# A change to a kernel

A Trainium2 kernel in raw Bass. Each change is traced through the code before it is run; then its result is given, and at the end why.

## The inputs

From the reference program:

~~~python
D_MODEL = 1024
BATCH = 1
SEQ = 256
DEPTH = 2
GRID_W = 64
CTX_LEN = 256
N_SUB = 3
D_FF = 2816
NA_HEADS = 8
NA_HEAD_DIM = 64
NA_KH = 8
NA_KW = 16
ML_HEADS = 4
ML_HEAD_DIM = 128
ML_CHUNK = 128
ROPE_THETA = 10000.0
SG_CHUNK = 128
SG_WIDTH = 2048
SG_GROUPS = 8
NA_WIDTH = NA_HEADS * NA_HEAD_DIM
ML_WIDTH = ML_HEADS * ML_HEAD_DIM
MIX_WIDTH = NA_WIDTH + ML_WIDTH
N_GATES = 4 * ML_HEADS
P_EVEN = 3 * NA_WIDTH + 4 * ML_WIDTH + N_GATES
SPLITS = (NA_WIDTH, 2 * NA_WIDTH, 3 * NA_WIDTH, 3 * NA_WIDTH + ML_WIDTH, 3 * NA_WIDTH + 2 * ML_WIDTH,
          3 * NA_WIDTH + 3 * ML_WIDTH, 3 * NA_WIDTH + 4 * ML_WIDTH)
N_EVEN = (DEPTH + 1) // 2
N_ODD = DEPTH // 2
EPS = 1e-6
HEAD_DIM = 64
BLOCK = 128
A_HEADS = 8
A_KV_HEADS = 2
WINDOW = 128
B_HEADS = 8
FOX_BIAS_INIT = 3.0
C_HEADS = 8
IDX_HEADS = 4
IDX_DIM = 64
DSA_TOPK_MAX = 256
D_HEADS = 8
MLA_Q_RANK = 256
MLA_KV_RANK = 128
MLA_NOPE = 64
MLA_ROPE = 32
MLA_V = 64
N_EXPERTS = 16
N_GROUPS = 4
TOPK_GROUPS = 1
def setup_inputs(seed=0):
    out = dict(first_inputs(seed))
    for name, value in second_inputs(seed + 1).items():
        if name != "x":
            out[name + "_2"] = value
    return out
def setup_inputs(seed=0):
    import zlib
    import numpy as np
    out = dict(_drawn_inputs(seed))
    spreads = {}
    factors = {'na_rpb': 8.0,
     'ml_head_g': 4.599,
     'sg_ln_g': 4.643,
     'sg_ln_b': 8.0,
     'even_b_f_2': 64.0,
     'even_sinks_2': 5.742,
     'odd_q_norm_2': 8.0,
     'odd_kv_norm_2': 8.0}
    for name, (base, spread) in spreads.items():
        noise = np.random.default_rng([zlib.crc32(name.encode()), seed]).standard_normal(out[name].shape)
        drawn = base * np.exp(spread * noise) if base else spread * noise
        out[name] = jnp.asarray(drawn.astype(out[name].dtype))
    for name, factor in factors.items():
        out[name] = (out[name] * factor).astype(out[name].dtype)
    return out
~~~

## The kernel

This version passes the check below. Parts that the changes do not touch are left out, as marked.

~~~python
from contextlib import ExitStack, nullcontext
import numpy as np
import concourse.bass as bass
from concourse import mybir
F32 = mybir.dt.float32
F32R = mybir.dt.float32r
I32 = mybir.dt.int32
ALU = mybir.AluOpType
ACT = mybir.ActivationFunctionType
AX = mybir.AxisListType
P = 128
D = 1024
KC = 8
T = 256
# ... lines 15 to 23 left out
class Signal:
    def __init__(self, sem, step=1):
        self.sem, self.step, self.count, self.at = sem, step, 0, {}
    def __call__(self, *key):
        self.count += self.step
        self.at[key] = self.count
        return self.sem, self.step
    def mark(self, *key):
        self.at[key] = self.count
# ... lines 33 to 35 left out
    def then_inc(self, sem, n):
        return self
# ... lines 38 to 49 left out
class Lane:
    def __init__(self, e):
        self.e, self.heard, self.counting = e, {}, isinstance(e, Counting)
    def wait_ge(self, signal, *key):
        n = signal.count if not key else signal.at.get(key, 0) if self.counting else signal.at[key]
        if self.heard.get(signal, 0) < n:
            self.heard[signal] = n
            self.e.wait_ge(signal.sem, n)
# ... lines 58 to 74 left out
def program(nc, dram):
    ctx = ExitStack()
    def signal(name, step=1):
        return Signal(ctx.enter_context(nc.semaphore(name)), step)
    def sb(where, name, shape, dt=F32):
        return where.enter_context(nc.sbuf_tensor(name, shape, dt))
    result = signal("s_result")
    act_out = signal("s_act_out")
    dve_out = signal("s_dve_out")
    pool_out = signal("s_pool_out")
# ... lines 85 to 93 left out
    banks = [ctx.enter_context(nc.psum_tensor(f"bank{i}", [P, 512], F32)) for i in range(8)]
    bank_of = {}
# ... lines 96 to 98 left out
    X = sb(ctx, "X", [P, KC, 2 * T])
# ... lines 100 to 108 left out
    ones = sb(ctx, "ones", [P, P])
# ... lines 110 to 154 left out
    with ExitStack() as mx:
# ... lines 156 to 168 left out
        with ExitStack() as ph:
# ... lines 170 to 173 left out
            ml.cs = const(ph, "mlcs", [P, 2, T])
# ... lines 175 to 204 left out
    with ExitStack() as ph:
# ... lines 206 to 216 left out
        sg.one = sb(ph, "sgone", [P, P], F32R)
# ... lines 218 to 242 left out
    moes = []
    def moe_room(l):
        q = Room()
        moes.append(q)
        with ExitStack() as ph:
# ... lines 248 to 252 left out
            q.gs = sb(ph, f"gs{l}", [P, 4, 8])
            q.top = sb(ph, f"top{l}", [P, 2, 8])
            q.sm = sb(ph, f"sm{l}", [P, 8, 2])
            q.tri = const(ph, f"tri{l}", [P, P], dram["tri"])
            q.iota = const(ph, f"iota{l}", [P, T], dram["iota"].partition_broadcast(P))
            q.rank = sb(ph, f"rank{l}", [P, 2, 4])
            q.most = sb(ph, f"most{l}", [1, 1])
            q.flag = sb(ph, f"flag{l}", [1, 1], I32)
# ... lines 261 to 266 left out
            q.H = sb(ph, f"mH{l}", [P, 2, 512])
            q.s = sb(ph, f"ms{l}", [P, 2, 512])
            q.HH = sb(ph, f"HH{l}", [P, 2, 4, T], F32R)
            q.HL = sb(ph, f"HL{l}", [P, 2, 4, T], F32R)
            q.wg = sb(ph, f"wg{l}", [P, KC, 16])
            q.wb = sb(ph, f"wb{l}", [P, KC, 16])
            q.st = sb(ph, f"mst{l}", [P, 2, 3, 6])
# ... lines 274 to 279 stand in the diff
    od = Room()
    with ExitStack() as mx:
        od.Y = sb(mx, "Y3", [P, 2, D])
        od.qc = sb(mx, "o_qc", [P, 8, T])
        od.kc = sb(mx, "o_kc", [P, T])
        od.qi = sb(mx, "o_qi", [P, 4, T])
        od.ki = sb(mx, "o_ki", [P, T])
# ... lines 287 to 311 left out
    od.qz, od.qr = X[:, :, T:2 * T], od.cq[:, 0:2, :]
# ... lines 313 to 343 left out
    def tensor_program(e):
# ... lines 345 to 348 left out
        def mm(out, lhsT, rhs, start, stop):
            return e.matmul(out, lhsT, rhs, start=start, stop=stop, skip_group_check=True)
        def claim(b, key, by, *drained):
            if b in st.drain:
                w.wait_ge(*st.drain[b])
            st.drain[b] = (by, *drained)
            bank_of[key] = b
            return banks[b]
        def bank(key, by, *drained):
# ... lines 358 to 360 left out
            return claim((st.turn - 1) % 8, key, by, *drained)
        def fill(n, cols=T):
# ... lines 363 to 367 left out
            w.wait_ge(dve_out, "ones")
            out = banks[b][:, 0:cols].rearrange("p (a b) -> p a b", b=P)
            for _ in range(n):
                mm(out, ones[:], ones[:].unsqueeze(1).to_broadcast([P, cols // P, P]), True, True)
# ... lines 372 to 411 left out
        def square_sum(nm, n, k):
            if k == 0:
                st.ssq = bank(("ssq", nm), dve_out, "mean", nm)
                st.kept.add(bank_of["ssq", nm])
                w.wait_ge(dve_out, "ones")
            deep = sq4 if n == T else sq
            w.wait_ge(act_out, "square", nm, k)
            mm(st.ssq[:, 0:n], ones[:], deep[:, k % (1024 // n), :], k == 0, k == KC - 1).then_inc(*result("ssq", nm, k))
        def last_square(nm):
            b = bank(("ssq", nm), dve_out, "mean", nm)
            w.wait_ge(dve_out, "run", nm, KC - 2)
            mm(b[:, 0:T], ones[:], sq4[:, (KC - 2) % 4, :], True, False)
            w.wait_ge(act_out, "square", nm, KC - 1)
            mm(b[:, 0:T], ones[:], sq4[:, (KC - 1) % 4, :], False, True).then_inc(*result("ssq", nm, KC - 1))
# ... lines 426 to 434 left out
        def token_square(nm, k):
            if k == 0:
                st.ssq = bank(("ssq", nm), dve_out, "mean", nm)
                st.kept.add(bank_of["ssq", nm])
                w.wait_ge(dve_out, "ones")
            w.wait_ge(act_out, "square", nm, k)
            for c in range(4):
                ins = mm(st.ssq[:, c:c + 1], sq[:, k % 2, P * c:P * c + P], ones[:, 0:1], k == 0 and c == 0, k == KC - 1)
# ... lines 443 to 445 left out
        def last_token_square(nm):
            b = bank(("ssq", nm), dve_out, "mean", nm)
            for k in (KC - 2, KC - 1):
                w.wait_ge(*((dve_out, "run", nm, k) if k < KC - 1 else (act_out, "square", nm, k)))
                for c in range(4):
                    ins = mm(b[:, c:c + 1], sq[:, k % 2, P * c:P * c + P], ones[:, 0:1], k == KC - 2 and c == 0, k == KC - 1)
            ins.then_inc(*result("ssq", nm, KC - 1))
        def token_roots(nm, by, *drained):
            b = bank(("roots", nm), by, *drained)
            w.wait_ge(dve_out, "diag", nm)
            mm(b[:], ones[:], rs[:], True, True).then_inc(*result("roots", nm))
        def first_mods():
            rows = [bank(("row", i), act_out, "held", i) for i in range(3)]
            for k in range(KC):
                w.wait_ge(first_in[k], 0)
                w.wait_ge(act_out, "silu c")
                for i, b in enumerate(rows):
# ... lines 463 to 470 left out
            for who in range(2):
                w.wait_ge(dve_out, "macc0", KC - 1, who)
                for m in range(4):
                    mm(b[:, 2 * (12 + m) + who:2 * (12 + m) + who + 1], acc0[:, who, P * m:P * m + P], ones[:, 0:1], True, True)
# ... lines 475 to 479 left out
        def first_pair(u, l, j, n, nw):
            pair = [bank(("fin", u, 0, 0), act_out, "silu", u, 0), bank(("fin", u, 0, 1), dve_out, "f", u, 0)]
            for k in range(KC):
                w.wait_ge(dve_out, *h_of(0, nw, k))
                for c, b in enumerate(pair):
# ... lines 485 to 487 left out
        def ffn(u, nm):
            f = ffns[u]
            l, j, n, nw = f.l, f.j, f.n, len(f.terms)
            for half, nf in enumerate(f.parts):
# ... lines 492 to 517 left out
        def attention(name, units, a, logits, values, pv_banks):
            for u in range(len(units) + 4):
                if u < len(units):
                    kd, qb, h = units[u]
                    b = claim(u % 2, ("logit", name, u), act_out, "exp", name, u)
                    logits(u, kd, qb, h, b).then_inc(*result("logit", name, u))
                v = u - 2
                if 0 <= v < len(units):
                    kd, qb, h = units[v]
                    b = claim(2 + v % 2, ("turned", name, v), act_out, "ET", name, v)
# ... lines 528 to 532 left out
                if 0 <= v:
                    kd, qb, h = units[v]
                    b = banks[pv_banks[v // 8 % len(pv_banks)]]
                    if v % 8 == 0:
                        claim(pv_banks[v // 8 % len(pv_banks)], ("pv", name, v // 8), dve_out, "y", name, v // 8)
# ... lines 538 to 554 left out
        def out_banks(out):
            for d in range(0, 6, 2):
                claim(5 + d // 2, (out, d), dve_out, out, d + 1)
# ... lines 558 to 585 left out
        def sum_of(i, *x):
            b = bank(("sum", i), dve_out, "centred", i)
            w.wait_ge(dve_out, "run x", i, KC - 3)
            mm(b[:, 0:T], ones[:], sq4[:, (KC - 3) % 2, :], True, False)
            for k in (KC - 2, KC - 1):
                w.wait_ge(dve_out, *x, k)
                ins = mm(b[:, 0:T], ones[:], X[:, k, 0:T], False, k == KC - 1)
            ins.then_inc(*result("sum", i))
        def layer_norm(i):
            square_sums(7 + i, T)
# ... lines 596 to 601 stand in the diff
                for s_ in range(2):
                    claim((5 if d == 4 else 0) + s_, ("xt", l, s_, i), act_out, "xt", l, s_, i)
            w.wait_ge(dve_out, f"wo{l}", d)
# ... lines 605 to 626 stand in the diff
            bs = [bank(("naq", m), dve_out, "naq", m) for m in range(4)]
            for k in range(KC):
                w.wait_ge(dve_out, *h_of(1, 1, k))
                for m, b in enumerate(bs):
                    wmm(("min", m, k), b[:, 0:T], hh[:, k, 0:T], hl[:, k, 0:T], k == 0, k == KC - 1, "naq", m)
            st.kept.remove(bank_of["roots", 1])
            project_tok("min", 8, 512, 4, h, act_out, "nav")
            def logits(u, kd, qb, hd, b):
                w.wait_ge(dve_out, "nak", hd // 2)
                w.wait_ge(pool_out, "na zero")
# ... lines 637 to 664 left out
            for d in range(2):
                for ch in range(4):
                    for kind, R in enumerate((ml.CR, ml.AR, ml.ER)[0:3 if ch < 2 else 2]):
# ... lines 668 to 688 left out
            w.wait_ge(dve_out, "va ones")
# ... lines 690 to 697 left out
            for n, u in enumerate(pairs):
# ... lines 699 to 750 left out
        def gating_mixer():
# ... lines 752 to 762 left out
            def gating(m):
# ... lines 764 to 767 left out
                w.wait_ge(act_out, "sg one")
                w.wait_ge(dve_out, "sg bias")
                for t, first in ((sg.bh, True), (sg.bl, False)):
                    mm(b[:, 0:T].rearrange("p (q t) -> p q t", q=2), sg.one[:], t[:, P * g:P * g + P].unsqueeze(1).to_broadcast([P, 2, P]),
# ... lines 772 to 804 left out
        def even_mixer():
            def h(k):
                return ("zl", 6, k)
            def logits(u, kd, qb, hd, b):
                n = P * (qb + 1)
                if kd == "sw":
                    w.wait_ge(pool_out, "ev zero")
# ... lines 812 to 862 left out
            for d in range(6):
                part(d, where(d), 0, 4)
                attend(1)
                if d == 4:
                    turned(2, claim(3, ("turn", "ev", 2), dve_out, "turn l", "ev", 2))
# ... lines 868 to 871 left out
            ends = [claim(d - 6, ("wo0", d), dve_out, "wo0", d)[:, 0:T] for d in (6, 7)]
# ... lines 873 to 881 left out
            turned(3, bank(("turn", "ev", 3), dve_out, "turn l", "ev", 3))
            result.mark("even phase")
            part(7, ends[1], 4, 6)
            for d in range(KC):
                part(d, where(d) if d < 6 else ends[d - 6], 6, KC)
                if d == 1:
                    token_banks(0)
# ... lines 889 to 896 stand in the diff
                n = P * (qb + 1)
                for hd in range(4):
                    b = bank(("idx", qb, hd), act_out, "idx", qb, hd)
                    w.wait_ge(pool_out, "od zero")
                    w.wait_ge(act_out, "oqi", 1)
                    mm(b[:, 0:n], od.qi[:, hd, P * qb:P * qb + P], od.ki[:, 0:n], True, True).then_inc(*result("idx", qb, hd))
                    yield
# ... lines 904 to 908 left out
        def odd_mixer():
            def h(k):
                return ("sp", 8, k)
            def root_sum():
                b = bank(("ossq",), dve_out, "omean")
                for lo, n in ((0, 2), (2, 1)):
                    for k in range(lo, lo + n):
                        w.wait_ge(act_out, "osq", k)
                        ins = mm(b[:, P * lo:P * lo + T], ones[:], od.lsq[:, k, :], k == lo, k == lo + n - 1)
# ... lines 918 to 969 left out
            def logits(u, kd, qb, hd, b):
                n = P * (qb + 1)
                q = slice(P * qb, P * qb + P)
                if kd == "la":
                    w.wait_ge(act_out, "ukvk", hd // 2)
                    w.wait_ge(act_out, "uq", hd // 2)
                    w.wait_ge(pool_out, "qr placed")
# ... lines 977 to 1007 left out
            ends = [claim(d - 6, ("wo1", d), dve_out, "wo1", d)[:, 0:T] for d in (6, 7)]
# ... lines 1009 to 1016 left out
                turned(i, bank(("turn", "od", i), dve_out, "turn l", "od", i))
            result.mark("odd phase")
            part(7, ends[1], 6, 8)
            for d in range(KC):
                part(d, where(d) if d < 6 else ends[d - 6], 0, 4)
                if d == 1:
                    token_banks(1)
# ... lines 1024 to 1042 stand in the diff
                for d in ds:
                    b = claim(b0 + d % 2, ("scat", l, g, d), dve_out, "moe x", l, g, d)
                    w.wait_ge(act_out, "PT", l, g)
                    w.wait_ge(dve_out, "YL", l, g, d // 4)
                    for s_ in range(S):
                        o = slice(T * s_, T * s_ + T)
                        mm(b[:, 0:T], q.YH[:, s_, P * d:P * d + P], q.PT[:, o], s_ == 0, False)
                        ins = mm(b[:, 0:T], q.YL[:, s_, P * d:P * d + P], q.PT[:, o], False, s_ == S - 1)
                    ins.then_inc(*result("scat", l, g, d))
            def gather(g, n, ds):
                w.wait_ge(act_out, "xt", l, 1, 2)
                w.wait_ge(dve_out, "pm", l, g)
                for d in ds:
                    b = claim(d % 2, ("xe", l, g, d), act_out, "xe t", l, g, d)
# ... lines 1057 to 1059 left out
            def gates(g, n):
                b = claim(3, ("ge", l, g), dve_out, "ge", l, g)
# ... lines 1062 to 1066 left out
            def places(g, n):
                b = claim(2, ("pt", l, g), act_out, "PT", l, g)
# ... lines 1069 to 1072 left out
            def group(g, n):
# ... lines 1074 to 1080 left out
                def gate(x):
                    bs = (x % 2,) if S == 1 else (0, 1)
                    for b in bs:
                        claim(b, ("gate", l, g, x, b), act_out, "silu m", l, g, x)
                    product(x, 0, bs, "moe a", l, g, x)
                def up(x):
                    bs = (2, 3)[0:S]
                    for b in bs:
                        claim(b, ("up", l, g, x, b), dve_out, "mH", l, g, x)
                    product(x, 1, bs, "moe b", l, g, x)
                def turn_h(x):
                    bs = (3,) if S == 1 else (2, 3)
                    for b in bs:
                        claim(b, ("turn h", l, g, x, b), dve_out, "HL", l, g, x)
# ... lines 1095 to 1099 left out
                def down(x, *cs):
                    for c in cs:
                        for half in range(2):
                            bs = (4 + half, 6 + half)[0:S]
                            if x == 0 and c == 0:
                                for b in bs:
                                    claim(b, ("down", l, g, b), dve_out, "YL", l, g, half)
# ... lines 1107 to 1115 left out
                if g == 0:
                    b = claim(6, ("spread", l), act_out, "spread", l)
                    w.wait_ge(dve_out, "diag", 7 + 2 * l)
                    mm(b[:], ones[:], rs[:], True, True).then_inc(*result("spread", l))
# ... lines 1120 to 1133 left out
                result.mark("h read", "moe", l, g)
# ... lines 1135 to 1150 left out
            def groups(n):
# ... lines 1152 to 1166 left out
                sum_of(2 * l + 1, "moe x", l, 3)
                st.kept.difference_update((2, 3))
                result.mark("moe", l)
                layer_norm(2 * l + 1)
            w.wait_ge(dve_out, "flag", l)
            was = (result.count, dict(w.heard), dict(st.drain), st.tile, len(order), st.turn)
            with e.If(e.value_load(q.flag[0:1, 0:1], min_val=0, max_val=1) == 0):
                groups(P)
            now, heard = result.count, w.heard
            result.count, w.heard, st.drain, st.tile, st.turn = was[0], dict(was[1]), dict(was[2]), was[3], was[5]
# ... lines 1177 to 1179 left out
            assert result.count == now
# ... lines 1181 to 1193 left out
        moe(0)
        odd_mixer()
        moe(1)
        assert st.tile % TILES == 0, st.tile
    def scalar_program(e):
# ... lines 1199 to 1223 left out
        def sqrt_table(*key):
            w.wait_ge(dve_out, "ones")
            act(warm[:], ones[:, 0:1], ACT.Sqrt, key=("warm", *key))
        def square(nm, n, k, *x):
# ... lines 1228 to 1237 left out
            e.activation((sq4 if n == T else sq)[:, k % deep, :], X[:, k, 0:n], ACT.Square).then_inc(*act_out("square", nm, k))
# ... lines 1239 to 1244 left out
        def fold(nm, k, *x):
# ... lines 1246 to 1250 left out
            e.activation(hh[:, k, o:o + T], X[:, k, 0:T], ACT.Copy, scale=g[:, k:k + 1]).then_inc(*act_out("zh", nm, k))
# ... lines 1252 to 1282 left out
        def ffn(u, nm):
            f = ffns[u]
            n = f.n
            for half, nf in enumerate(f.parts):
# ... lines 1287 to 1350 left out
        def mixer0():
# ... lines 1352 to 1402 left out
            for h in range(4):
                w.wait_ge(result, "kt", h)
                act(X[:, h // 2::2, T + P * (h % 2):T + P * (h % 2) + P],
# ... lines 1406 to 1411 left out
            for kind, R in enumerate((ml.MR, ml.WR)):
                e.activation(hh[0:4, 4:8, P * kind:P * kind + P].rearrange("p (d c) t -> p d c t", d=2),
                             R[:, :, 0:T].rearrange("p d (c t) -> p d c t", c=2), ACT.Copy).then_inc(*act_out("row parts", kind))
            def scaled_keys(n, unit):
# ... lines 1416 to 1423 left out
                e.activation(ml.KS[:, n % 3, :], X[:, 2 * ch + h // 2, o:o + P], ACT.Copy,
                             scale=ml.CC[:, col + 4:col + 5]).then_inc(*act_out("ks", n))
            for n, unit in enumerate(pairs):
# ... lines 1427 to 1470 left out
        def gating_mixer():
# ... lines 1472 to 1482 left out
            for n in range(4):
                taken(4 * KC)
                w.wait_ge(result, "sgv", n)
                if n == 0:
                    w.wait_ge(const_in["sgbs"], 0)
                    w.wait_ge(pool_out, "sg zero")
                    e.activation(sg.bh[0:1, :], sg.bs[:], ACT.Copy).then_inc(*act_out("sg bias"))
                    e.activation(sg.one[0:1, :], ones[0:1, :], ACT.Copy).then_inc(*act_out("sg one"))
# ... lines 1491 to 1528 left out
        def scaled_parts(nm, bias, parts, h_free=()):
            for k in range(KC):
                if bias is not None:
                    w.wait_ge(dve_out, "scaled", nm, k)
                    e.activation(X[:, k, 0:T], X[:, k, 0:T], ACT.Identity, bias=bias[:, k:k + 1]).then_inc(*act_out("ln x", nm, k))
                if parts:
# ... lines 1535 to 1537 left out
                    e.activation(hh[:, k, 0:T], X[:, k, 0:T], ACT.Copy).then_inc(*act_out("sp", nm, k))
# ... lines 1539 to 1543 left out
        def even_mixer():
# ... lines 1545 to 1555 left out
            w.wait_ge(pool_out, "cum zero")
# ... lines 1557 to 1609 left out
        def odd_mixer():
            w.wait_ge(dve_out, "moe", 0)
            w.wait_ge(result, "moe", 0)
            def root():
                w.wait_ge(dve_out, "omean")
                e.activation(rs[:], rs[:], ACT.Sqrt).then_inc(*act_out("oroot"))
                w.wait_ge(dve_out, "ones")
                act(warm[:], ones[:, 0:1], ACT.Exp, key=("warm", "od"))
# ... lines 1618 to 1693 left out
        def moe(l, *before):
            q = moes[l]
# ... lines 1696 to 1702 left out
            e.activation(q.R[0][:], q.lg[:], ACT.Sigmoid).then_inc(*act_out("aff", l))
            w.wait_ge(dve_out, "mean rs", l)
            w.wait_ge(result, "xt", l, KC - 1)
            w.wait_ge(dve_out, "stats", l, 2)
            for i in range(3):
                d0, d1 = TOKEN_PIECES[i]
                for s_ in range(2):
                    e.activation(q.Xt[:, s_, P * d0:P * d1], banks[bank_of["xt", l, s_, i]][:, 0:P * (d1 - d0)], ACT.Identity,
                                 scale=q.rt[:, s_:s_ + 1], bias=q.rt[:, 2 + s_:3 + s_]).then_inc(*act_out("xt", l, s_, i))
            def gather(g, n, ds):
                w.wait_ge(result, "h read", *(("moe", l, g - 1) if g else ("wo0", "wo1")[l:l + 1]))
# ... lines 1714 to 1725 left out
            def group(g, n):
# ... lines 1727 to 1731 left out
                def gate(x):
                    taken(4 * KC)
                    w.wait_ge(result, "moe a", l, g, x)
# ... lines 1735 to 1787 left out
            w.wait_ge(dve_out, "flag", l)
            was = (act_out.count, slab_high.count, dict(w.heard), st.tile, st.split)
            with e.If(e.value_load(q.flag[0:1, 0:1], min_val=0, max_val=1) == 0):
                groups(P)
            now, heard = (act_out.count, slab_high.count), w.heard
            act_out.count, slab_high.count, w.heard, st.tile, st.split = was[0], was[1], dict(was[2]), was[3], was[4]
            with e.Else():
                groups(T)
            assert now == (act_out.count, slab_high.count)
# ... lines 1797 to 1816 left out
        moe(0, "even phase")
        act_out.mark("moe", 0)
        layer_norm(1, True, ["moe", 0, 3])
# ... lines 1820 to 1822 left out
        moe(1, "odd phase")
        layer_norm(3, False)
    def vector_program(e):
# ... lines 1826 to 1851 left out
        def behind():
            w.wait_ge(dve_out)
# ... lines 1854 to 1874 left out
        def inv_root(nm, n, scale, eps):
# ... lines 1876 to 1880 left out
            for i, o in enumerate(range(0, n, T)):
# ... lines 1882 to 1891 left out
        def first_mods():
            e.memset(ones[:], 1.0).then_inc(*dve_out("ones"))
# ... lines 1894 to 1907 left out
            for k in range(KC):
                w.wait_ge(x_in, 0)
                e.tensor_tensor(ffns[1].xr[:, k, :], X[:, k, :], rs[:], ALU.mult).then_inc(*dve_out("xr", k))
# ... lines 1911 to 1927 left out
        def fold(nm, k):
# ... lines 1929 to 1931 left out
            e.scalar_tensor_tensor(hl[:, k, o:o + T], X[:, k, 0:T], g[:, k:k + 1], hh[:, k, o:o + T].bitcast(F32), ALU.mult,
# ... lines 1933 to 1939 left out
        def run_x(i, k, *x):
# ... lines 1941 to 1943 left out
            e.tensor_tensor(sq4[:, k % 2, :], X[:, k, 0:T], X[:, 0, 0:T] if k == 1 else sq4[:, (k - 1) % 2, :],
                            ALU.add).then_inc(*dve_out("run x", i, k))
        def fold_root(nm):
            inv_root(nm, T, 1.0 / D, 1e-6)
            e.memset(rs[:, T:W1], 1.0).then_inc(*dve_out("root ones", nm))
# ... lines 1949 to 1968 left out
        def norm(nm, g, terms, n, tmp):
            w.wait_ge(const_in["ng"], 0)
            for wi, (row, _, scale) in enumerate(terms):
# ... lines 1972 to 1981 left out
            for u in range(U + 1):
                if u < U:
# ... lines 1984 to 1991 left out
                    e.scalar_tensor_tensor(tmp[:, u % 4, :], X[:, k, c], GV[:, wi, k:k + 1], r[:, c], ALU.mult,
# ... lines 1993 to 2000 left out
        def ffn(u, nm):
            f = ffns[u]
            n = f.n
            for half, nf in enumerate(f.parts):
# ... lines 2005 to 2034 left out
                if half == 0:
                    for wi, (r, q) in enumerate(f.terms):
# ... lines 2037 to 2040 left out
                for d in range(KC):
# ... lines 2042 to 2047 left out
                    for wi in range(len(f.terms)):
                        c = slice(T * wi, T * wi + T)
                        e.scalar_tensor_tensor(X[:, d, c], b[:, c], HG[:, wi, d:d + 1], X[:, d, c], ALU.mult,
# ... lines 2051 to 2058 left out
        def attention(name, units, a, mask, out):
            for u in range(len(units) + 4):
                if u < len(units):
# ... lines 2062 to 2066 left out
                    w.wait_ge(result, "logit", name, u)
# ... lines 2068 to 2096 left out
        def residual(name, d, scale=None, o=0):
# ... lines 2098 to 2100 left out
            if scale is None:
                e.scalar_tensor_tensor(X[:, d, 0:T], X[:, d, 0:T], ALPHA, b, ALU.mult, ALU.add).then_inc(*dve_out(name, d))
            else:
                e.scalar_tensor_tensor(X[:, d, 0:T], b, scale[:, d:d + 1], X[:, d, 0:T], ALU.mult,
                                       ALU.add).then_inc(*dve_out(name, d))
        def mixer0():
# ... lines 2107 to 2117 left out
            def mask(u, kd, qb, h, n):
                w.wait_ge(pool_out, "bias sum", u)
# ... lines 2120 to 2143 left out
            def rotate(name, src):
                w.wait_ge(const_in["mlcs"], 0)
                behind()
                for hp in range(2):
                    w.wait_ge(result, name, hp)
                    e.tensor_tensor(ml.r1[:, 2 * hp:2 * hp + 2, :], banks[bank_of[name, hp]][:].rearrange("p (h t) -> p h t", h=2),
                                    bc(ml.cs[:, 1, :], 2), ALU.mult).then_inc(*dve_out(name, hp))
                behind()
                e.tensor_tensor(src[:, :, 0:T], src[:, :, 0:T], bc(ml.cs[:, 0, :], 4), ALU.mult).then_inc(*dve_out(name, "cos"))
# ... lines 2153 to 2162 left out
            e.memset(ml.va[:, :, :, 128:129], 1.0).then_inc(*dve_out("va ones"))
# ... lines 2164 to 2216 left out
            for kind, R in enumerate((ml.MR, ml.WR)):
# ... lines 2218 to 2223 left out
            for n, unit in enumerate(pairs):
# ... lines 2225 to 2304 left out
        def gating_mixer():
# ... lines 2306 to 2321 left out
            def layer_norms():
# ... lines 2323 to 2327 left out
                e.tensor_reduce(sg.st[:, :, 6], sg.st[:, :, 0:4], AX.X, ALU.add).then_inc(*dve_out("v sum"))
# ... lines 2329 to 2382 left out
        def scaled_parts(nm, g, parts):
            for k in range(KC + 1):
                if k < KC:
                    w.wait_ge(dve_out, "rs", nm, 0)
                    e.scalar_tensor_tensor(X[:, k, 0:T], X[:, k, 0:T], g[:, k:k + 1], rs[:, 0:T], ALU.mult,
                                           ALU.mult).then_inc(*dve_out("scaled", nm, k))
                if k and parts:
                    w.wait_ge(act_out, "sp", nm, k - 1)
                    w.wait_ge(dve_out, "scaled", nm, k - 1)
                    e.tensor_tensor(hl[:, k - 1, 0:T], X[:, k - 1, 0:T], hh[:, k - 1, 0:T].bitcast(F32),
                                    ALU.subtract).then_inc(*dve_out("sp", nm, k - 1))
        def layer_norm(i, parts):
            b = banks[bank_of["sum", i]]
            w.wait_ge(result, "sum", i)
            for k in range(KC):
                e.scalar_tensor_tensor(X[:, k, 0:T], b[:, 0:T], -1.0 / D, X[:, k, 0:T], ALU.mult, ALU.add).then_inc(*dve_out("centred k", i, k))
# ... lines 2399 to 2402 left out
        def token_stats(l, before, *pieces):
            q = moes[l]
            w.wait_ge(act_out, before)
            w.wait_ge(result, before)
            for i in pieces:
                d0, d1 = TOKEN_PIECES[i]
                w.wait_ge(result, "xt", l, d1 - 1)
                for s_ in range(2):
                    e.bn_stats(q.st[:, s_, i, :], banks[bank_of["xt", l, s_, i]][:, 0:P * (d1 - d0)]).then_inc(*dve_out("stats", l, i))
        def even_mixer():
# ... lines 2413 to 2418 left out
            def scaled(k):
                e.scalar_tensor_tensor(X[:, k, 0:T], X[:, k, 0:T], ng[:, 6, k:k + 1], rs[:, 0:T], ALU.mult,
# ... lines 2421 to 2436 left out
            def evac_heads(key, m, dst, *heads):
                taken(KC)
                w.wait_ge(result, key, m)
                for i, hd in enumerate(heads):
# ... lines 2441 to 2443 left out
            def mask(u, kd, qb, h, n):
                w.wait_ge(pool_out, "mask", "ev", u)
# ... lines 2446 to 2500 left out
        def selection():
# ... lines 2502 to 2504 left out
            for qb in range(2):
# ... lines 2506 to 2538 left out
                e.tensor_reduce(od.cn[:, 0:1], wk, AX.X, ALU.add).then_inc(*dve_out("n gt", qb))
# ... lines 2540 to 2559 left out
        def odd_mixer():
            w.wait_ge(act_out, "moe", 0)
            w.wait_ge(result, "moe", 0)
# ... lines 2563 to 2617 left out
            def mask(u, kd, qb, h, n):
# ... lines 2619 to 2621 left out
                w.wait_ge(pool_out, "mask", "od", u)
# ... lines 2623 to 2655 left out
        def moe(l, *before):
            q = moes[l]
            aff, sl, m1, e1, e2, gt = q.R
            one = q.gs[:, 1, :].rearrange("p (q g) -> p q g", q=2)
            def step(ins, *key):
                ins.then_inc(*dve_out("moe", l, *key))
            w.wait_ge(act_out, *before)
            w.wait_ge(result, *before)
            nm = 7 + 2 * l
            behind()
            for s_ in range(2):
# ... lines 2667 to 2677 stand in the diff
                                       ALU.mult, ALU.add).then_inc(*dve_out("logit t", l, s_))
            w.wait_ge(act_out, "root", nm)
            e.reciprocal(q.rt[:, 0:2], q.rt[:, 0:2]).then_inc(*dve_out("rs", nm))
            behind()
            for s_ in range(2):
                e.scalar_tensor_tensor(q.lg[:, s_, :], q.lt[:, s_, :], q.rt[:, s_:s_ + 1], q.c16[:, 1, :], ALU.mult,
                                       ALU.add).then_inc(*dve_out("logits", l))
            e.scalar_tensor_tensor(q.rt[:, 2:4], q.mv[:, :, 0], -1.0, q.rt[:, 0:2], ALU.mult, ALU.mult).then_inc(*dve_out("mean rs", l))
            w.wait_ge(const_in[f"rb{l}"], 0)
            w.wait_ge(act_out, "aff", l)
            step(e.tensor_tensor(sl[:], aff[:], bc(q.rb[:], 2), ALU.add), "sel")
# ... lines 2689 to 2693 left out
            step(e.tensor_reduce(q.gs[:, 0, :], q.pr[:], AX.X, ALU.max), "best pair")
            g4 = [q.gs[:, i, :].rearrange("p (q g) -> p q g", q=2) for i in range(4)]
            src, dst, tmp = g4[0], g4[1], g4[2]
            behind()
            step(e.tensor_reduce(q.sm[:, 0, :], src, AX.X, ALU.max), "best group")
# ... lines 2699 to 2704 left out
            step(e.tensor_reduce(q.sm[:, 1, :], tmp, AX.X, ALU.max), "first")
# ... lines 2706 to 2708 left out
            step(e.tensor_scalar(q.gs[:, 3, :], q.gs[:, 1, :], 1.0, BIG, ALU.subtract, ALU.mult), "others")
            behind()
            step(e.tensor_tensor(m1[:].rearrange("p q (g x) -> p (q g) x", x=4), s4, q.gs[:, 3, :].unsqueeze(2).to_broadcast([P, 8, 4]),
                                 ALU.add), "m1")
            behind()
            for t in range(2):
                step(e.max(q.top[:, t, :], m1[:, t, :]), "top", t)
            behind()
            step(e.memset(q.top[:, :, 2:8], -4 * BIG), "two")
            behind()
# ... lines 2719 to 2731 stand in the diff
                    for t in range(2):
                        e.tensor_scalar(q.Pm[:, g, t, :], q.iota[:], q.rank[:, t, g:g + 1], one[:, t, g:g + 1],
                                        ALU.is_equal, ALU.mult).then_inc(*dve_out("pm", l, g))
            behind()
            places(0)
            behind()
            step(e.tensor_scalar(e1[:], e2[:], -3 * BIG, None, ALU.is_equal), "experts")
            behind()
            step(e.tensor_tensor(gt[:], e1[:], aff[:], ALU.mult), "weights")
            behind()
            step(e.tensor_reduce(q.sm[:, 2, :], gt[:], AX.X, ALU.add), "weight")
# ... lines 2743 to 2747 left out
            def scatter(g, b0, ds=range(KC)):
                for d in ds:
                    w.wait_ge(result, "scat", l, g, d)
                    if g:
                        w.wait_ge(dve_out, "moe x", l, g - 1, d)
                    else:
                        w.wait_ge(pool_out, "ln x", l, d)
                    e.scalar_tensor_tensor(X[:, d, 0:T], X[:, d, 0:T], ALPHA if g == 0 else 1.0, banks[b0 + d % 2][:, 0:T], ALU.mult,
                                           ALU.add).then_inc(*dve_out("moe x", l, g, d))
# ... lines 2757 to 2766 left out
            def group(g, n):
# ... lines 2768 to 2775 left out
                def up(x):
                    taken(4 * KC)
                    w.wait_ge(result, "moe b", l, g, x)
# ... lines 2779 to 2823 left out
            def groups(n):
# ... lines 2825 to 2830 left out
                for d in range(KC):
                    scatter(3, 2, (d,))
                    if 1 <= d <= KC - 3:
                        run_x(2 * l + 1, d, "moe x", l, 3)
                taken(2 * KC)
                dve_out.mark("moe", l)
                layer_norm(2 * l + 1, l == 0)
            was = (dve_out.count, slab_low.count, dict(w.heard), st.tile, st.split)
            with e.If(e.value_load(q.flag[0:1, 0:1], min_val=0, max_val=1) == 0):
                groups(P)
            now, heard = (dve_out.count, slab_low.count), w.heard
            dve_out.count, slab_low.count, w.heard, st.tile, st.split = was[0], was[1], dict(was[2]), was[3], was[4]
            with e.Else():
                groups(T)
            assert now == (dve_out.count, slab_low.count)
# ... lines 2846 to 2865 left out
        moe(0, "even phase")
# ... lines 2867 to 2869 left out
        moe(1, "odd phase")
    def pool_program(e):
# ... lines 2872 to 2879 left out
        def zero(t, *key):
            w.wait_ge(pool_out)
            e.memset(t, 0.0).then_inc(*pool_out(*key))
# ... lines 2883 to 2885 left out
        def slot(name, u):
            w.wait_ge(pool_out)
            if u >= 2:
                w.wait_ge(dve_out, "nm", name, u - 2)
        def sloped(name, a, u, dist):
# ... lines 2891 to 2893 left out
            e.tensor_scalar(a.mask[:, u % 2, 0:n], dist[:, qb, 0:n], -float(np.float32(2.0) ** np.float32(-(h + 1))), None,
                            ALU.mult).then_inc(*pool_out("mask", name, u))
# ... lines 2896 to 2910 left out
        pool_out.mark("na zero")
        zero(na.added[:, :, T:2 * T], "ctx bias")
        def bias(u):
            _, qb, h = NA[u]
            if u >= 2:
                w.wait_ge(pool_out, "bias sum", u - 2)
# ... lines 2917 to 2920 left out
        for u in range(16):
# ... lines 2922 to 2924 left out
            w.wait_ge(pool_out)
            e.tensor_tensor(na.added[:, u % 2, 0:T], na.bias[:, u % 2, :], na.mask[:, NA[u][1], :],
                            ALU.add).then_inc(*pool_out("bias sum", u))
# ... lines 2928 to 2941 left out
        zero(sg.one[:].bitcast(F32), "sg zero one")
# ... lines 2943 to 2952 left out
        pool_out.mark("ev zero")
# ... lines 2954 to 2958 left out
        for u in range(16, 32):
# ... lines 2960 to 2962 left out
            e.tensor_scalar(ev.a.mask[:, u % 2, 0:n], ev.cam[:, qb, 0:n], ev.cc[:, qb, h:h + 1], None,
                            ALU.add).then_inc(*pool_out("mask", "ev", u))
        for l, before in ((0, "even phase"), (1, "odd phase")):
            if l:
                phase("moe", 0)
# ... lines 2968 to 2973 left out
                pool_out.mark("od zero")
                w.wait_ge(dve_out, "done", "rot", "kr")
                w.wait_ge(pool_out)
                e.tensor_copy(od.kz[64:96], od.kr[64:96, :].unsqueeze(1).to_broadcast([32, 8, T])).then_inc(*pool_out("kr placed"))
                w.wait_ge(dve_out, "cos", "rot", "qr")
                for i in range(4):
                    r = slice(32 * i, 32 * i + 32)
                    w.wait_ge(pool_out)
                    e.tensor_tensor(od.qz[64:96, i::4, :], od.qr[r], od.rt[r], ALU.add).then_inc(*pool_out("qr placed"))
                w.wait_ge(dve_out, "dd")
                for u in range(16, 32):
                    sloped("od", od.a, u, od.dd)
            phase(before)
            for name in ("rw", "rb", "first", "tri", "iota"):
                load(f"{name}{l}")
            q = moes[l]
            w.wait_ge(const_in[f"rw{l}"], 0)
            w.wait_ge(const_in["lng"], 0)
# ... lines 2992 to 2997 stand in the diff
                w.wait_ge(pool_out)
                e.tensor_tensor(x, x, rs[:, 0:T], ALU.mult).then_inc(*pool_out("ln scaled", l, d))
                w.wait_ge(pool_out)
                e.tensor_tensor(x, x, rs[:, T:2 * T], ALU.add).then_inc(*pool_out("ln centred", l, d))
                w.wait_ge(pool_out)
                e.tensor_scalar(x, x, lng[:, 2 * l, d:d + 1], lng[:, 4 + 2 * l, d:d + 1], ALU.mult, ALU.add).then_inc(*pool_out("ln x", l, d))
    def sync_program(e):
        w = Lane(e)
        e.dma_start(cvec[:], dram["cvec"]).then_inc(*const_in["cvec"](0))
        for k in range(KC):
# ... lines 3008 to 3011 left out
            if k == 1:
                e.dma_start(X[:], dram["xT"]).then_inc(*x_in(0))
# ... lines 3014 to 3020 left out
        for k in range(0, KC, 2):
            w.wait_ge(act_out, "ln x", 10, k + 1)
            e.dma_start(dram["out"][:, k:k + 2, :], X[:, k:k + 2, 0:T]).then_inc(*out_sent[k // 2](0))
# ... lines 3024 to 3027 left out
    signals = [result, act_out, dve_out, pool_out, slab_high, slab_low, *raw_in, *mod_in, cb_in, cb_late, *first_in, *bias_in, x_in, *out_sent, *const_in.values()]
# ... lines 3029 to 3033 left out
    for s in signals:
        s.count = 0
# ... lines 3036 to 3054 left out
def shape_constants():
# ... lines 3056 to 3066 left out
    cs = np.zeros((P, 2, T), f)
    cs[:, 0] = np.repeat(co, 2, 0)
    cs[0::2, 1] = -si
    cs[1::2, 1] = si
    c["mlcs"] = cs
# ... lines 3072 to 3100 left out
    c["tri"] = np.triu(np.ones((P, P), f), 1)
# ... lines 3102 to 3139 left out
def stream(a, order):
# ... lines 3141 to 3184 left out
    for i, names in enumerate(order):
        for j, name in enumerate(names):
# ... lines 3187 to 3202 left out
~~~

## The check

Each version is built for the chip and then run in the instruction-level simulator with its race detector on. The run must end, and the outputs must be finite and agree with the reference within bounds. A version can fail by a data race, a semaphore race, a deadlock, NaN or inf, wrong values, a read of memory that it has not written, or a refusal by the build. The simulator fills memory that was never written with NaN and refuses most reads of bytes that still belong to an earlier tile.

## Change 1, to the kernel above

~~~diff
--- before.py
+++ after.py
@@ -274,6 +274,7 @@
             q.mv = sb(ph, f"mmv{l}", [P, 2, 2])
             q.rt = sb(ph, f"mrt{l}", [P, 4])
             q.c16 = sb(ph, f"c16{l}", [P, 2, 16])
+            q.cs = sb(ph, f"mcs{l}", [P, 2, 4, 16])
             q.lt = sb(ph, f"mlt{l}", [P, 2, 16])
             q.lg = sb(ph, f"mlg{l}", [P, 2, 16])
     moe_room(0)
@@ -596,6 +597,11 @@
         def token_banks(l):
             for s_ in range(2):
                 claim(2 + s_, ("xt", l, s_, 0), act_out, "xt", l, s_, 0)
+            claim(4, ("aff", l), dve_out, "logit t", l, 1)
+        def column_sums(l):
+            b = banks[bank_of["xt", l, 0, 1]]
+            w.wait_ge(pool_out, "column sums", l)
+            mm(b[:, T:T + 32].rearrange("p (a x) -> p a x", a=2), ones[:], moes[l].cs[:, :, 0, :], True, True).then_inc(*result("c16", l))
         def token_turn(l, d):
             i, o = token_piece(d)
             if d in (4, 6):
@@ -605,22 +611,17 @@
             for s_ in range(2):
                 ins = e.transpose(banks[bank_of["xt", l, s_, i]][:, o:o + P], X[:, d, P * s_:P * s_ + P], ident[:])
             ins.then_inc(*result("xt", l, d))
-        def token_logits(l):
-            q = moes[l]
-            b = claim(7, ("c16", l), dve_out, "c16", l)
-            w.wait_ge(pool_out, "wb", l)
-            for half, m in enumerate((q.wg, q.wb)):
-                for d in range(KC):
-                    ins = mm(b[:, 16 * half:16 * half + 16], ones[:], m[:, d, :], d == 0 and half == 0, d == KC - 1)
-            ins.then_inc(*result("c16", l))
-            token_turn(l, KC - 2)
-            b = claim(4, ("aff", l), dve_out, "logit t", l, 1)
-            for d in range(KC):
-                if d == KC - 2:
-                    token_turn(l, KC - 1)
-                for s_ in range(2):
-                    ins = mm(b[:, 16 * s_:16 * s_ + 16], X[:, d, P * s_:P * s_ + P], q.wg[:, d, :], d == 0 and s_ == 0, d == KC - 1)
-            ins.then_inc(*result("aff", l))
+        def token_logit(l, d):
+            b = banks[bank_of["aff", l]]
+            w.wait_ge(dve_out, f"wo{l}", d)
+            w.wait_ge(pool_out, "wg", l)
+            for s_ in range(2):
+                ins = mm(b[:, 16 * s_:16 * s_ + 16], X[:, d, P * s_:P * s_ + P], moes[l].wg[:, d, :], d == 0 and s_ == 0, d == KC - 1)
+            ins.then_inc(*result("aff", l, d))
+        def token_last(l):
+            for d in (KC - 2, KC - 1):
+                token_turn(l, d)
+                token_logit(l, d)
         def mixer0():
             def h(k):
                 return h_of(1, 2, k)
@@ -889,8 +890,12 @@
                 if d in (2, 4, 6):
                     token_turn(0, d - 2)
                     token_turn(0, d - 1)
+                    if d == 6:
+                        column_sums(0)
+                    for i in range(3) if d == 4 else range(3, 6) if d == 6 else ():
+                        token_logit(0, i)
             result.mark("h read", "wo0")
-            token_logits(0)
+            token_last(0)
             st.kept.difference_update((0, 1, 5, 6, 7))
         def selection():
             for qb in range(2):
@@ -1024,19 +1029,22 @@
                 if d in (2, 4, 6):
                     token_turn(1, d - 2)
                     token_turn(1, d - 1)
+                    if d == 6:
+                        column_sums(1)
+                    for i in range(3) if d == 4 else range(3, 6) if d == 6 else ():
+                        token_logit(1, i)
             result.mark("h read", "wo1")
-            token_logits(1)
+            token_last(1)
             st.kept.difference_update((0, 1, 5, 6, 7))
         def moe(l):
             q = moes[l]
             one = q.gs[:, 1, :].rearrange("p (q g) -> p q g", q=2)
-            b = claim(7, ("rank", l), dve_out, "flag", l)
+            b = claim(7, ("rank", l), dve_out, "moe", l, "rank")
             w.wait_ge(dve_out, "moe", l, "group")
             w.wait_ge(const_in[f"tri{l}"], 0)
             mm(b[:, 8:12], ones[:], one[:, 0, :], True, False)
-            mm(b[:, 8:12], ones[:], one[:, 1, :], False, True)
-            mm(b[:, 0:4], q.tri[:], one[:, 0, :], True, True)
-            mm(b[:, 4:8], q.tri[:], one[:, 1, :], True, False)
+            mm(b[:, 8:12], ones[:], one[:, 1, :], False, True).then_inc(*result("count", l))
+            mm(b[:, 0:8], q.tri[:], q.gs[:, 1, :], True, False)
             mm(b[:, 4:8], ones[:], one[:, 0, :], False, True).then_inc(*result("rank", l))
             def scatter(g, n, b0, ds=range(KC)):
                 S = n // P
@@ -2667,11 +2675,11 @@
                 step(e.bn_aggr(q.mv[:, s_, :], q.st[:, s_, :, :].rearrange("p a b -> p (a b)")), "mean and variance", s_)
             behind()
             e.tensor_scalar(q.rt[:, 0:2], q.mv[:, :, 1], 1e-5, None, ALU.add).then_inc(*dve_out("mean", nm))
-            c = banks[bank_of["c16", l]]
+            c = banks[bank_of["xt", l, 0, 1]]
             w.wait_ge(result, "c16", l)
-            e.tensor_scalar(q.c16[:, 0, :], c[:, 0:16], -1.0, None, ALU.mult).then_inc(*dve_out("c16", l))
-            e.tensor_copy(q.c16[:, 1, :], c[:, 16:32]).then_inc(*dve_out("c16", l))
-            w.wait_ge(result, "aff", l)
+            e.tensor_scalar(q.c16[:, 0, :], c[:, T:T + 16], -1.0, None, ALU.mult).then_inc(*dve_out("c16", l))
+            e.tensor_copy(q.c16[:, 1, :], c[:, T + 16:T + 32]).then_inc(*dve_out("c16", l))
+            w.wait_ge(result, "aff", l, KC - 1)
             behind()
             for s_ in range(2):
                 e.scalar_tensor_tensor(q.lt[:, s_, :], q.c16[:, 0, :], q.mv[:, s_, 0:1], banks[bank_of["aff", l]][:, 16 * s_:16 * s_ + 16],
@@ -2719,13 +2727,12 @@
             for t in range(2):
                 step(e.match_replace(e2[:, t, :], q.top[:, t, :], m1[:, t, :], -3 * BIG), "picked", t)
             b = banks[bank_of["rank", l]]
-            w.wait_ge(result, "rank", l)
-            behind()
-            step(e.tensor_copy(q.rank[:], b[:, 0:8].rearrange("p (q g) -> p q g", q=2)), "rank")
-            behind()
+            w.wait_ge(result, "count", l)
             step(e.tensor_reduce(q.most[:], b[0:1, 8:12], AX.X, ALU.max), "most")
             behind()
             e.tensor_scalar(q.flag[:], q.most[:], 128.0, None, ALU.is_gt).then_inc(*dve_out("flag", l))
+            w.wait_ge(result, "rank", l)
+            step(e.tensor_copy(q.rank[:], b[:, 0:8].rearrange("p (q g) -> p q g", q=2)), "rank")
             w.wait_ge(const_in[f"iota{l}"], 0)
             def places(*gs):
                 for g in gs:
@@ -2992,6 +2999,12 @@
             for m, i, key in ((q.wg, 2 * l, "wg"), (q.wb, 4 + 2 * l, "wb")):
                 w.wait_ge(pool_out)
                 e.tensor_tensor(m[:], q.rw[:], lng[:, i, :].unsqueeze(2).to_broadcast([P, KC, 16]), ALU.mult).then_inc(*pool_out(key, l))
+            for half, m in enumerate((q.wg, q.wb)):
+                w.wait_ge(pool_out)
+                e.tensor_tensor(q.cs[:, half, :, :], m[:, 0:4, :], m[:, 4:8, :], ALU.add).then_inc(*pool_out("column sums", l))
+            for n in (2, 1):
+                w.wait_ge(pool_out)
+                e.tensor_tensor(q.cs[:, :, 0:n, :], q.cs[:, :, 0:n, :], q.cs[:, :, n:2 * n, :], ALU.add).then_inc(*pool_out("column sums", l))
             w.wait_ge(act_out, "spread", l)
             for d in range(KC):
                 x = X[:, d, 0:T]
~~~

### Trace

1. The hunks in order.
- Room: adds `q.cs` [P,2,4,16] F32, 512 bytes per partition, per layer.
- `token_banks`: also claims bank 4 as `("aff", l)`. New `column_sums` writes columns 256:288 of the bank of `("xt", l, 0, 1)`.
- `token_logits` is removed; `token_logit` and `token_last` replace it. Bank 7 is no longer claimed for c16.
- Even and odd final loops: logits 0-2 at d=4, column sums and logits 3-5 at d=6.
- Tensor `moe`: bank 7 drains at `"moe", l, "rank"`; a new increment `"count"`; the two tri products become one of 8 columns.
- Vector: c16 is read from the xt bank, the aff wait is by `KC - 1`, and `most`/`flag` move ahead of the rank copy.
- Pool: a tree of sums into `q.cs`.

2. Pool sums. Each half does `m[:, 0:4, :] + m[:, 4:8, :]`, leaving 4 rows. n=2 adds rows 2,3 onto 0,1; n=1 adds row 1 onto row 0. Row 0 then sums all eight d. Every instruction has `w.wait_ge(pool_out)` in front, so the different Q7 cores and the reuse in place are ordered. Output and first input coincide exactly. All operands are SBUF F32, which Pool may use. The matmul waits for the last `"column sums"` value, and its rhs [P,2,16] matches the output view of 32 columns. Every byte of row 0 is written before that read.

3. Where does `column_sums` land? `token_turn(l, 4)` claims banks 5 and 6 for piece 1, and transposes of d=4,5 fill columns 0:256. `column_sums` follows in the same d=6 iteration, so the key exists. Columns 256:288 lie inside the 512-column bank. Its start=True clears only written bits, and the transposed data stays. Nothing accumulates in bank 5 afterwards, so values survive.

4. Can bank 5 be read meanwhile? `token_stats` waits for `"xt", l, d1 - 1`, which is xt 5 for piece 1, and that increment precedes the column-sums matmul. If VectorE runs piece 1 before residual 7, its `bn_stats` shares bank 5 with a PE write. If it runs after residual 7, part 7's result, issued after the column sums, orders them. The calls of `token_stats` are left out, so this stays undecided.

5. Later users of bank 5. ScalarE's xt read waits for `"mean rs"`, issued after both c16 reads on the same signal, and the next claim waits for act xt. The old content is drained before reuse.

6. Bank 4 logits. d=0, s_=0 starts and clears the bank; s_=1 writes columns 16:32 with clear bits and overwrites; d=1..7 accumulate. The interleaved transposes go to banks 5, 6, 0 and 1, and column sums to 5, so no other start clears bank 4. Each d waits for `wo{l}`, d and `"wg"`. At d=4, logits 0..2 need wo 2, while turn 3 has already needed wo 3. At d=6, logit 5 needs wo 5, which turn 5 needed. Final d=6,7 run in `token_last`, and the Vector wait is on d=7. All eight terms are present.

7. Can the earlier Pool waits form a cycle? Tensor at d=4 now waits for `"wg"`, and Pool for `phase(before)`. The Tensor mark stands before `part(7, ends[1], ...)`, ahead of the loop. The Scalar and Vector marks are left out; the printed lines show no cycle. Bank 4's earlier claim waits for whatever `st.drain` holds.

8. Removed waits. `token_logits` took the `"wb"` wait; the column sums come after wb on Pool's chained signal. Bank 7's previous holder is output pair d=4,5, drained by wo 5, and the rank claim waits on that.

9. Rank arithmetic. `q.gs[:, 1, :]` has 8 columns, q=0 in 0:4 and q=1 in 4:8. The 8-column product starts the group; the ones product then adds to 4:8 where the bits are set. Columns 8:12 keep the finished count though their bits are cleared. Sums equal the old ones.

10. Who touches bank 7 after `"count"`? The Tensor order is: two products to `b[:, 8:12]`, the second with `.then_inc(*result("count", l))`, then `mm(b[:, 0:8], q.tri[:], ...)`, then `mm(b[:, 4:8], ones[:], ...)` with `"rank"`. Vector does `w.wait_ge(result, "count", l)` and at once `tensor_reduce(q.most[:], b[0:1, 8:12], ...)`. Does anything hold the tri product until that read is done? Between them Tensor has no wait on `dve_out`. Does anything hold the read until rank? That wait now stands after `"flag"`. So PE writes to bank 7 on all partitions, and a VectorE read of partition 0 in bank 7, are unordered in both directions.

11. Do disjoint columns close it? Per the Trainium skill's PSUM page, a PE write and a VectorE read on one bank and quadrant at once collide even at disjoint columns, and the guard must be by bank × quadrant. Partition 0 is in quadrant 0, which both matmuls write. The old order waited for `"rank"`, after every write. This window exists in both layers. The two products are short, so actual overlap depends on semaphore latency.

12. Rest of the Vector move. `flag` follows `most` through `behind()`. The rank copy waits for `"rank"`, and a `behind()` precedes `places(0)`, so `q.rank` is settled. The bank's drain names the rank copy, its last reader.

13. Weighing: arithmetic, coverage and the accumulation bits hold. The earliest possible trouble is the unseen `bn_stats` against column sums in bank 5; the one proven by printed lines is bank 7, where `most` is read while the rank products may be writing. A data race through a PSUM bank conflict is forecast. The remaining doubt is whether the short products overlap the read in a way the check counts.

Verdict before the run: it fails with a data race (chance of passing: 45 in 100).

### Result

The version failed with a data race.

~~~text
PsumBankConflict: PSUM bank conflict (core 0): DVE READ(bank7) and the earlier PE WRITE(bank7) both use PSUM bank 7, partitions 0-31, and nothing orders them: the earlier instruction is PE instruction #9445 and engine DVE is only synchronized with PE instructions through #9443.
Prior Instruction I-21469 :  PE Matmult out=[dt.float32@bank7_set+4:[[512, 128], [1, 4]]] in=[dt.float32@gs0_set+8:[[32, 128], [1, 4]], dt.float32@ones_set:[[128, 128], [1, 128]]] start_tensor_calc=False stop_tensor_calc=True tile_size=(128, 128) tile_position=(0, 0)  update:S[s_result]++1
Current Instruction I-8738 : DVE TensorReduce wait:S[s_result]>=647 out=[dt.float32@most0_set:[[1, 1], [1, 1]]] in=[dt.float32@bank7_set+8:[[512, 1], [1, 4]]] op=AluOpType.max axis=AxisListType.X  update:S[s_dve_out]++1
~~~

## Trying a fix

Steps 10 and 11 found it: PE #9445 is layer 0's ones product into bank7, still unordered when I-8738 reads for `most0`, since 647 (`"count"`) reaches only #9443. The rank products need a Tensor wait on `"most"`; this keeps the early flag. The same line serves layer 1.

~~~diff
--- before.py
+++ after.py
@@ -1045,4 +1045,5 @@
             mm(b[:, 8:12], ones[:], one[:, 0, :], True, False)
             mm(b[:, 8:12], ones[:], one[:, 1, :], False, True).then_inc(*result("count", l))
+            w.wait_ge(dve_out, "moe", l, "most")
             mm(b[:, 0:8], q.tri[:], q.gs[:, 1, :], True, False)
             mm(b[:, 4:8], ones[:], one[:, 0, :], False, True).then_inc(*result("rank", l))
~~~

The reduce finishes before either rank product starts, and the rank copy already waits for the last of them, so bank 7 is never shared. No cycle appears: `"most"` needs only `"count"`, issued before the new wait. No count or space changes. The remaining risk is a hidden fault, chiefly `bn_stats` beside the column sums in bank 5, or a left-out bound on values. Chance of passing: 84 in 100.

The patched version passed the check.

The run confirms that ordering the rank products behind `most` suffices for this check; the patched version was not run on a chip. The patch cures the fault and keeps the early flag. It gives up overlap of the rank products with the reduce and the Vector steps before it. "needs only `"count"`" is too narrow: `most` also follows the "picked" steps. Waiting for "rank" before `most` would also mend it, but would put the flag behind the rank products again.

## Why change 1 failed

The rule comes from the Trainium skill's PSUM page: two engines collide per bank × quadrant, at disjoint columns too. Before the change, Vector waited for "rank", after every product in the bank, ahead of its first read. On a chip an overlap gives status 1004 and can give wrong read data, so a chip run is exposed whenever the timing overlaps (not run).

The trace in hindsight. The forecast was right, by the right cause. Steps 10 and 11 decided it, and both hold. The doubt in step 13, whether short products overlap "in a way the check counts", is settled: the message objects that "nothing orders them". Steps 4, 7 and part of 6 rested on left-out lines. The `bn_stats` question of step 4 concerns lines that the patched version keeps, `column_sums` into the bank of `("xt", l, 0, 1)` included; that version passed, so the simulator found no conflict there. How a chip would behave on that point is not run.

To carry over. When a read of PSUM is moved ahead of a later wait so that it starts after only part of a bank's matmuls, list every access by another engine still to come in that bank and quadrant, and see that a wait orders each one after the read; disjoint columns do not protect the read.
